# A change to a kernel

A Trainium2 kernel in Tile. Each change is traced through the code before it is run; then its result is given, and at the end why.

## The inputs

From the reference program:

~~~python
D_MODEL = 1024
BATCH = 1
SEQ = 128
DEPTH = 2
DEC_BATCH = 1
DEC_SEQ = 512
PAST_LEN = 128
GRID_W = 64
DIFF_HEADS = 4
DIFF_DH = 64
RET_HEADS = 4
RET_DK = 64
RET_DV = 128
RET_CHUNK = 128
MLA_HEADS = 4
MLA_Q_LORA = 384
MLA_KV_LORA = 256
MLA_NOPE = 128
MLA_ROPE = 64
MLA_V = 128
N_BRANCH = 3
BRANCH_W = 512
D_FF = 4 * D_MODEL
Q_BLOCK = 128
ROT_DIM = 64
ROPE_BASE = 10000.0
EPS = 1e-6
SPLIT_SIZES = (
    DIFF_HEADS * 2 * DIFF_DH,
    DIFF_HEADS * 2 * DIFF_DH,
    DIFF_HEADS * 2 * DIFF_DH,
    RET_HEADS * RET_DK,
    RET_HEADS * RET_DK,
    RET_HEADS * RET_DV,
    RET_HEADS * RET_DV,
    MLA_Q_LORA,
    MLA_KV_LORA,
    MLA_ROPE,
    N_BRANCH * D_MODEL,
)
D_IN = sum(SPLIT_SIZES)
kernel_name = "hybrid_diffretmla_diffusion_step"
F32 = jnp.float32
_first_inputs = setup_inputs
_narrow_inputs = setup_inputs
~~~

The reference program's inputs, by name, type and shape:

~~~text
x_prompt: float32 [1, 128, 1024]
x_sample: float32 [1, 512, 1024]
cache_diff_k: float32 [1, 2, 128, 8, 64]
cache_diff_v: float32 [1, 2, 128, 4, 128]
cache_mla_ckv: float32 [1, 2, 128, 256]
cache_mla_krope: float32 [1, 2, 128, 64]
state_ret: float32 [1, 2, 2, 4, 64, 128]
c: float32 [1, 1024]
c_ctx: float32 [1024]
w_mod: float32 [2, 1024, 6144]
b_mod: float32 [2, 6144]
norm1: float32 [2, 1024]
norm2: float32 [2, 1024]
w_in: float32 [2, 1024, 6848]
diff_qn: float32 [2, 64]
diff_kn: float32 [2, 64]
diff_lambda: float32 [2, 4, 64]
diff_subln: float32 [2, 128]
ret_decay: float32 [2, 2, 4]
ret_gn: float32 [2, 128]
mla_qa_norm: float32 [2, 384]
w_mla_qb: float32 [2, 384, 768]
mla_kva_norm: float32 [2, 256]
w_mla_kvb: float32 [2, 256, 1024]
mla_qn: float32 [2, 192]
mla_kn: float32 [2, 192]
w_branch: float32 [2, 3, 512, 1024]
w_out: float32 [2, 1024, 1024]
w_up: float32 [2, 1024, 4096]
w_down: float32 [2, 4096, 1024]
~~~

## The kernel

This version passes the check below. Parts that the changes do not touch are left out, as marked.

~~~python
from contextlib import ExitStack
import math
import concourse.bass as bass
import concourse.tile as tile
from concourse import mybir
from concourse._compat import with_exitstack
F32 = mybir.dt.float32
F32R = mybir.dt.float32r
AF = mybir.ActivationFunctionType
ALU = mybir.AluOpType
AX = mybir.AxisListType
PSUM = bass.MemoryType.PSUM
# ... lines 13 to 16 left out
T = 640
# ... lines 18 to 23 left out
@with_exitstack
def body(ctx, tc, ins, outs):
    nc = tc.nc
    DEPTH = ins["w_in"].shape[0]
    MUL, ADD, SUB = ALU.mult, ALU.add, ALU.subtract
    const = ctx.enter_context(tc.tile_pool(name="const", bufs=1))
    sb = ctx.enter_context(tc.tile_pool(name="sb", bufs=1))
# ... lines 31 to 37 stand in the diff
    cnt = [0]
    eng = dict(pe=0.0, a=0.0, v=0.0, p=0.0, sp=0.0, dma=0.0)
    LAT = dict(pe=0.2, a=0.146, v=0.114, p=0.12, dma=0.0)
    info = {}
    rel = {k: [0.0] * n for k, n in BUFS.items()}
    fin = [0.0]
# ... lines 44 to 95 left out
    def slot(t, cost):
        for a, b in held:
            if b <= t:
                continue
            if t + cost <= a:
                break
            t = b
        return t
    def begin(e, cost, reads, writes, fast):
        t = max(eng[e], after(e, reads, writes))
        return slot(t, cost) if shares(e, reads, writes, fast) else t
    slow = [27.0, 0.0]
    def est(e, cost, reads, writes, fast=False):
        t = begin(e, cost, reads, writes, fast)
        if shares(e, reads, writes, fast):
            held.append((t, t + cost))
# ... lines 112 to 122 left out
    def dma(out, in_, q="sp"):
        n = 4
        for s in out.shape:
            n *= s
        c = {"sp": 0.5, "p": 1.04, "a": 0.5}[q]
        t0 = max(eng[q], after("dma", [in_], [out]))
        eng[q] = t0 + c
        if n < 65536:
            e = max([e for t, e in sent[-48:] if t <= t0] + [t0 + 1.1]) + n / 360e3
        else:
            e = eng["dma"] = max(eng["dma"], t0 + 1.1) + n / 360e3
            sent.append((t0, e))
        note("dma", e + 0.9, [in_], [out])
        {"sp": nc.sync, "p": nc.gpsimd, "a": nc.scalar}[q].dma_start(out=out, in_=in_)
# ... lines 137 to 139 left out
    def get(tag, shape, dt=F32):
        avail[tag] -= 1
        assert avail[tag] >= 0, tag
        t = alloc(ps if tag in PS else sb, shape, dt, tag, BUFS[tag])
        owner[t.name] = tag
        rel[tag].sort()
        info[t.name] = [rel[tag].pop(0), {}, {}, 0.0]
        return t
    def free(*ts_):
        for t in ts_:
            tag = owner.pop(t.name)
            avail[tag] += 1
            rel[tag].append(info.pop(t.name)[3])
# ... lines 153 to 157 left out
    def need(**kw):
        while not has(kw):
            yield "idle"
# ... lines 161 to 166 left out
    def written(*ts_):
        while any(w > eng["pe"] for t in ts_ for w, _ in info[t.name][1].values()):
            yield "idle"
    def s5(dt=F32R, shape=(128, 2, T)):
        return get("s5", shape, dt)
    class Keys:
# ... lines 173 to 175 left out
        def hl(self, c0, c1, p0=0, p1=128):
# ... lines 177 to 181 left out
        def slot(self, g, c0, c1):
            if c0 >= 640:
                t, c0, c1 = self.x, c0 - 640, c1 - 640
            else:
                t = self.m
            return t[64 * g:64 * g + 64, g, c0:c1], t[64 - 64 * g:128 - 64 * g, g, c0:c1], t[:, g, c0:c1]
        def free(self):
            free(self.m, self.x)
# ... lines 190 to 200 left out
        def free(self):
            free(*self.t)
            if self.x is not None:
                free(self.x)
# ... lines 205 to 245 left out
    def side(gen, first=False):
# ... lines 247 to 249 left out
        else:
            sides.append(s)
# ... lines 252 to 270 left out
    def mm(out, lhsT, rhs, start, stop, beside=False):
        n = rhs.free_size()
        kind = 2 if lhsT.dtype != F32R else int(lhsT.shape[0] == 64)
        cost = max(0.222, n / 600.0) if kind == 2 else max(0.108, n / 2400.0 + 0.0135) + TURN.get((turn[0], kind), 0.0)
        turn[0] = kind
        est("pe", 0.02 if beside else cost, [lhsT, rhs], [out])
        nc.tensor.matmul(out, lhsT, rhs, start=start, stop=stop)
    def mm3(out, a, b, start, stop):
        (ah, al), (bh, bl) = a, b
        mm(out, ah, bh, start, False)
        mm(out, ah, bl, False, False)
        mm(out, al, bh, False, stop)
# ... lines 283 to 303 left out
    def tt(out, in0, in1, op, engs="v"):
        n = out.free_size()
        costs = {"v": c_dve(n)}
        if "p" in engs and not inps(out, in0, in1):
            costs["p"] = 0.15 + 0.0021 * n
        e = choose(costs, [in0, in1], [out])
        est(e, costs[e], [in0, in1], [out])
        (nc.vector if e == "v" else nc.gpsimd).tensor_tensor(out=out, in0=in0, in1=in1, op=op)
# ... lines 312 to 317 left out
    def cp(out, in_, engs="va", scale=None):
        costs = {"v": c_dve(out.free_size(), not inps(in_)), "a": c_act(in_)}
        costs = {e: costs[e] for e in engs}
        e = choose(costs, [in_] + aps(scale), [out], True)
        est(e, costs[e] + 0.05 * bool(aps(scale)), [in_] + aps(scale), [out], True)
        if e == "a":
            nc.scalar.activation(out=out, in_=in_, func=AF.Copy, **({} if scale is None else {"scale": scale}))
        elif scale is None:
            nc.vector.tensor_copy(out, in_)
        else:
            nc.vector.tensor_scalar(out=out, in0=in_, scalar1=scale, scalar2=None, op0=ALU.mult)
    def split(src, h, lo):
        cp(h, src)
        tt(lo, src, h, SUB, "vp")
    def splits(src, h, lo):
        yield "a"
        cp(h, src)
        yield "v"
        tt(lo, src, h, SUB, "vp")
# ... lines 337 to 342 left out
    def square(out, in_):
        if choose({"a": c_act(in_), "v": c_dve(out.free_size())}, [in_], [out]) == "a" or inps(in_):
            act(out, in_, AF.Square)
        else:
            tt(out, in_, in_, MUL)
    def two(a):
        return a.rearrange("p (a b) -> p a b", a=2)
    ident = const.tile([128, 128], F32, name="ident")
    ones = const.tile([128, 128], F32R, name="ones")
    bones = const.tile([128, 128], F32R, name="bones")
    ropeC = const.tile([128, 512], F32, name="ropeC")
    ropeS = const.tile([128, 512], F32, name="ropeS")
    dist = const.tile([128, 896], F32, name="dist")
    posc = const.tile([128, 4], F32, name="posc")
    decb = const.tile([128, 2, 2, 2], F32, name="decb")
    lgn = const.tile([128, 2, 2], F32, name="lgn")
    epst = const.tile([128, 1], F32, name="epst")
    pc = const.tile([128, 58], F32, name="pc")
    bmod = const.tile([128, 96], F32, name="bmod")
    cT = const.tile([128, 8, 32], F32, name="cT")
    modT = const.tile([128, DEPTH, 48, 2], F32, name="modT")
    AB = const.tile([128, DEPTH, 2, 2, 8], F32, name="AB")
    lam = const.tile([128, 2], F32, name="lam")
    lg = const.tile([128, 2, 2, 4], F32, name="lg")
    lgp = const.tile([128, 2, 2, 2], F32, name="lgp")
    cX = const.tile([128, 8, 2], F32, name="cX")
    nlb = const.tile([128, 2, 4], F32, name="nlb")
    decc = const.tile([128, 2, 2, 4], F32, name="decc")
# ... lines 371 to 390 left out
    def add_chunk(src, kt, w, sels):
        nchunk[0] += 1
        for s in sels:
            units.append((nchunk[0] - 1, src, kt, w, s))
    SLOTS = ("R0", "R1", "Mk", "M", "Q0", "Q1", "D0q", "D0k", "D0", "D1q", "D1k", "D1")
    def gat(l, slot):
        return ([2, 2, 0, 0, 8, 0, 0, 2, 2, 0, 2, 6], [2, 2, 0, 0, 8, 0, 2, 2, 0, 0, 2, 6] or [2, 2, 0, 0, 8, 0, 0, 2, 2, 0, 2, 6])[l][SLOTS.index(slot)]
    def plan(l):
        wi = ins["w_in"][l].rearrange("(k p) n -> p k n", p=128)
        def fm(o, n, src=wi, kt=8, k0=0):
            w = 1024 // kt
            for i in range(0, n, w):
                m = min(w, n - i)
                add_chunk(src[:, k0:k0 + kt, o + i:o + i + m], kt, m,
# ... lines 405 to 408 left out
        qb = ins["w_mla_qb"][l].rearrange("(k p) n -> p k n", p=128)
        kvb = ins["w_mla_kvb"][l].rearrange("(k p) n -> p k n", p=128)
        wb = [ins["w_branch"][l, i].rearrange("(k p) n -> p k n", p=128) for i in range(3)]
# ... lines 412 to 422 left out
        def gates(n):
            for _ in range(n // 2):
# ... lines 425 to 436 left out
        for p in range(2):
            qkv(p)
            gates(gat(l, f"Q{p}"))
# ... lines 440 to 448 left out
        wo = ins["w_out"][l].rearrange("(k p) n -> p k n", p=128)
        fm(0, 1024, wo)
        wu = ins["w_up"][l].rearrange("(k p) n -> p k n", p=128)
        wd = ins["w_down"][l].rearrange("(k p) n -> p k n", p=128)
# ... lines 453 to 464 left out
    alts = {2: "pt"}
# ... lines 466 to 470 left out
    def loader():
        for k in range(nchunk[0]):
            yield from need(stg=1)
            _, src, kt, w, _ = first_unit[k]
            t = get("stg", [128, 1024])
            v = t[:, 0:kt * w].rearrange("p (k n) -> p k n", k=kt)
            if isinstance(src, list):
                for i, x in enumerate(src):
                    dma(v[:, :, 64 * i:64 * i + 64], x)
            else:
                dma(v, src)
            staged[k] = (t, v)
            yield "idle"
    def feeder():
        for i, (key, _, kt, w, sel) in enumerate(units):
# ... lines 486 to 536 left out
    def gemm_half(w, xh, xl, kt, evac, c0, c1, ready=None, every=3, box=None):
# ... lines 538 to 542 left out
        for k in range(kt):
            if ready is not None:
                yield from until(lambda: ready(k, c0 // 320))
            for i, (W, X) in enumerate(((wh, xh), (wh, xl), (wl, xh))):
                mm(g, W[:, k, :], X(k)[:, c0:c1], k == 0 and i == 0, k == kt - 1 and i == 2)
# ... lines 548 to 550 left out
        if box is not None and not box:
            yield from need(f=1)
            box.append(ft())
# ... lines 554 to 558 left out
        for c0, c1 in H2:
            yield from gemm_half(w, xh, xl, kt, evac, c0, c1, ready)
        wfree(w)
    def gemm_raw(xh, xl, kt, scale=None):
        w = yield from wget()
        box = []
        for c0, c1 in H2:
            yield from gemm_half(w, xh, xl, kt, lambda g, a, b: cp(box[0][:, a:b], g, scale=scale), c0, c1, box=box)
        wfree(w)
        return box[0]
    def gemm_first(xh, xl, kt, evacs, ready, step=8):
        ws_ = []
        for _ in evacs:
            ws_.append((yield from wget()))
        bs = {}
        for k0 in range(0, kt, step):
            for h, (c0, c1) in enumerate(H2):
                if h not in bs:
                    bs[h] = []
                    for _ in evacs:
                        yield from until(lambda: has({"g": 1}) or (step < kt and has({"tp": 1})))
                        bs[h].append(bank("g" if has({"g": 1}) else "tp"))
                for k in range(k0, k0 + step):
                    yield from until(lambda: ready(k, h))
                    for w, b in zip(ws_, bs[h]):
                        for i, (W, X) in enumerate(((w[0], xh), (w[0], xl), (w[1], xh))):
                            mm(b[:, 0:c1 - c0], W[:, k, :], X(k)[:, c0:c1], k == 0 and i == 0, k == kt - 1 and i == 2)
# ... lines 586 to 593 left out
    def to_raw(r, scale=None, engs="va"):
        def ev(g, c0, c1):
            cp(r[:, c0:c1], g, engs, scale)
        return ev
    def rstd(mat, a, y, n, d, parts=()):
# ... lines 599 to 603 left out
        yield from need(sc=1)
        b = bank("sc")
        for i in range(2):
            if not parts:
                mm(b[:, i, 0:hn], mat[:, :].bitcast(F32), a[:, i * hn:i * hn + hn], True, True)
            for c, m, h, lo in parts:
                c0, c1 = max(c, i * hn), min(c + m, i * hn + hn)
                if c0 < c1:
                    for j, x in enumerate((h, lo)):
                        mm(b[:, i, c0 - i * hn:c1 - i * hn], mat, x[:, c0 - c:c1 - c], j == 0, j == 1)
        pt = b[:, :, 0:hn]
        a, y = a[:, 0:n], y[:, 0:n]
        yield "a"
        act(two(y), pt, AF.Ln, scale=1.0 / d, bias=epst[:, 0:1])
# ... lines 618 to 620 left out
        stt(two(a), pt, d * EPS, two(a), ADD, MUL)
        free(b)
        stt(y, a, 3.0 * d, y, SUB, MUL)
        yield "v"
    def row_sums(p, a, mat, n):
        for t in range(5):
            mm(p[:, n * t:n * t + n], a[:, 128 * t:128 * t + 128], mat, t == 0, t == 4)
    def row_rstd(y, z, n, d, fac, s=None):
# ... lines 629 to 632 left out
        act(a, y, AF.Square)
        yield "v"
        stt(a, z, d * EPS, a, ADD, MUL)
        stt(y, a, 3.0 * d, y, SUB, MUL)
        if s is None:
# ... lines 638 to 643 stand in the diff
            yield "a"
# ... lines 645 to 651 stand in the diff
            h, lo, _ = keys.slot(g, c0, c1)
            yield from splits(src[r], h, lo)
    def rope(x, t, n=NL):
        m = x.shape[0]
        est("v", c_dve(n), [x[:, 0:n]], [t[:, 0:n]])
        nc.vector.stream_shuffle(out=t[:, 0:n], in_=x[:, 0:n], mask=SWAP)
        yield "v"
        tt(x[:, 0:n], x[:, 0:n], ropeC[0:m, 0:n], MUL, "vp")
        tt(t[:, 0:n], t[:, 0:n], ropeS[0:m, 0:n], MUL, "vp")
        yield "v"
        tt(x[:, 0:n], x[:, 0:n], t[:, 0:n], ADD)
        yield "v"
    def conditioning(c_st):
# ... lines 665 to 674 left out
        stt(sg, p0[:, 0:16], 0.0, t1, ALU.min, SUB)
        act(sg, sg, AF.Exp)
        for i in range(2):
            tt(cT[:, :, i], sg[:, 8 * i:8 * i + 8], p0[:, 8 * i:8 * i + 8], MUL)
# ... lines 679 to 686 left out
    def params(brow, rows, rows2):
        yield from until(lambda: "x" in done)
        yield from written(brow, rows)
        yield from need(tp=1)
# ... lines 691 to 694 left out
        cp(bmod, p1[:, 0:96])
        cp(pc[:, 0:32], p1[:, 128:160])
        free(brow, rows, p1)
        done["p"] = 1
        yield from until(lambda: "m" in done)
        dma(ropeC, ins["const_rope"][0], "p")
        dma(ropeS, ins["const_rope"][1], "p")
        dma(posc, ins["const_posc"], "p")
        dma(dist, ins["const_dist"], "p")
        yield from until(lambda: "r" in done)
        yield from written(rows2)
        yield from need(tp=1)
        p1 = bank("tp")
        tr(p1[:, 0:26], rows2[0:26, 0:128], 26)
        yield
        cp(pc[:, 32:58], p1[:, 0:26])
        free(rows2, p1)
# ... lines 712 to 717 left out
        yield from need(f=3)
        dl, pr, tmp = ft(), ft(), ft()
        rd, u, d2, s, s2, acc = (tmp[:, 16 * i:16 * i + 16] for i in range(6))
        dma(dl[:, 0:512], ins["diff_lambda"].rearrange("l a d -> (l a d)").partition_broadcast(128), "p")
        dma(rd, ins["ret_decay"].rearrange("l a h -> (l a h)").partition_broadcast(128), "p")
        yield 6.0
        dv = dl[:, 0:512].rearrange("p (l a b d) -> p l a b d", l=2, a=2, b=2)
        pv = pr[:, 0:256].rearrange("p (l a d) -> p l a d", l=2, a=2)
        for l in range(2):
            tt(pv[:, l], dv[:, l, :, 0, :], dv[:, l, :, 1, :], MUL)
# ... lines 728 to 733 left out
        for l in range(2):
            li = 0.8 - 0.6 * math.exp(-0.3 * l)
            stt(lam[:, l:l + 1], s4[:, 2 * l + 1:2 * l + 2], -li, s4[:, 2 * l:2 * l + 1], ADD, SUB)
# ... lines 737 to 742 left out
        tt(s, u, d2, MUL)
        tt(s2, s, s, MUL)
        nc.vector.memset(acc, 1.0 / 19.0)
        for n in (17, 15, 13, 11, 9, 7, 5, 3, 1):
            tt(acc, acc, s2, MUL)
            ts(acc, acc, 1.0 / n, op0=ADD)
        tt(acc, acc, s, MUL)
# ... lines 750 to 764 left out
    def mod_load(hf, k):
        t = s5(F32, (128, 1024))
        for i, c in ((0, 1024 + 512 * hf), (512, 512 * hf)):
            dma(t[:, i:i + 512], ins["w_mod"][0, 128 * k:128 * k + 128, c:c + 512])
        return t
    def mod_mm(pm, k, t):
        for qd in range(4):
            mm(pm[32 * qd:32 * qd + 32, 0:256], cT[:, k, :], t[:, 256 * qd:256 * qd + 256], k == 0, k == 7, qd > 0)
# ... lines 773 to 786 left out
    def mod_fin(hf, pm):
        yield from need(f=1)
        m = ft()
        cp(m[:, 0:256], pm[:, 0:256])
        free(pm)
        yield "v"
        yield from need(tp=1)
# ... lines 794 to 798 left out
        pv = p2[:, 0:256].rearrange("p (b w q c) -> p b w q c", b=2, w=2, q=2)
        for w in range(2):
# ... lines 801 to 803 left out
            for c in range(2):
                tt(ov[:, :, :, c], pv[:, :, w, :, c], bm, ADD)
            mod_scale(0, t0, 4)
        free(p2)
    def mods(l, a, b, gap, start=lambda: True):
# ... lines 809 to 812 left out
        while todo or q:
            if accs is None:
                yield from need(p=4 - len(q))
                accs = [get("p", [128, T]) for _ in range(2)]
            while todo and len(q) < 2 and has({"p": 1}):
                t0, n, k = todo.pop(0)
                w = get("p", [128, T])
                dma(w[:, 0:128 * n], ins["w_mod"][l, 128 * k:128 * k + 128, 128 * t0:128 * (t0 + n)])
                q.append((t0, n, k, w))
# ... lines 822 to 835 left out
            if k == 7:
# ... lines 837 to 859 left out
                pv = p2[:, 0:2 * n].rearrange("p (j c) -> p j c", c=2)
# ... lines 861 to 902 left out
    def norm(l, which):
        base = 0 if which == 0 else 24
        hs, ts_, ok, shared = [], {}, set(), {}
        def half(b):
# ... lines 907 to 914 left out
            pt = shared["b"][:, b, 0:320]
# ... lines 916 to 926 left out
            for j in range(8):
# ... lines 928 to 936 left out
                tt(t, xt(j)[:, c0:c1], y, MUL, "vp")
# ... lines 938 to 961 left out
    def hl(s, c0=0, c1=T, p0=0, p1=128):
# ... lines 963 to 976 left out
    def softmax_tile(parts, base, n, r):
        yield from need(sc=1, p=1)
        p = get("p", [128, T])
        sc = bank("sc")
        halves = [(b, c1 - c0, parts(base + c0, base + c1)) for b, (c0, c1) in enumerate(H2 if n == T else ((0, n),))]
        last = len(halves[0][2]) - 1
        for i in range(last + 1):
            for b, m, ops in halves:
                mm(sc[:, b, 0:m], *ops[i], i == 0, i == last)
        sv = sc[:, :, 0:320] if n == T else sc[:, 0, 0:n]
# ... lines 987 to 994 left out
        free(sc)
        yield "v"
        return p, sm
    def pv_pair(Ps, v_of, dst):
        grp = ((0, 1), (2, 3), (4,))
        pts = []
        def prep(g):
            yield from need(tp=1, pt=1)
# ... lines 1003 to 1009 left out
            pt = get("pt", [128, 2, 512], F32R)
            pts.append(pt)
            yield from splits(tp[:, 0:n], pt[:, 0, 0:n], pt[:, 1, 0:n])
# ... lines 1013 to 1015 left out
        yield from need(pv=1)
        pb = bank("pv")
        pv = pb[:, 0:256]
        for gi, g in enumerate(grp):
            for i, kt in enumerate(g):
                c = slice(256 * i, 256 * i + 256)
                mm3(pv, v_of(kt), (pts[gi][:, 0, c], pts[gi][:, 1, c]), kt == 0, kt == 4)
# ... lines 1023 to 1027 left out
        dst(pv)
        free(pb)
    def pv_ctx(P, v, dst):
        yield from need(tp=1, pt=1)
        tp = bank("tp")
        tr(tp[:, 0:128], P[:, 0:128])
        free(P)
        pt = get("pt", [128, 2, 512], F32R)
        yield from splits(tp[:, 0:128], pt[:, 0, 0:128], pt[:, 1, 0:128])
        free(tp)
        yield ""
        yield from need(pv=1)
        pb = bank("pv")
        mm3(pb[:, 0:128], v, (pt[:, 0, 0:128], pt[:, 1, 0:128]), True, True)
        free(pt)
# ... lines 1043 to 1045 left out
    def to_cols(o, c0, n):
        return lambda pv: cp(o["t"][:, c0:c0 + n], pv)
    def start_o(o):
        yield from need(o=1)
        o["t"] = get("o", [128, T])
    def mla_scores(hd, qn, qr, ql, R, kn, kro, V):
        a = hd % 2
        pp = slice(64 * a, 64 * a + 64)
        vof = V.of(slice(128 * a, 128 * a + 128))
        o = {}
        def normed(p, sm, n):
            r = small(1)
            est("v", 0.08, [sm], [r])
            nc.vector.reciprocal(r, sm)
            cp(p[:, 0:n], p[:, 0:n], scale=r)
        def parts(qt):
# ... lines 1062 to 1069 stand in the diff
            for qt in (2 * st_, 2 * st_ + 1):
                p, sm = yield from softmax_tile(parts(qt), 0, T, R[:, qt:qt + 1])
                normed(p, sm, T)
                Ps.append(p)
            def go(Ps=Ps, st_=st_, f=fin[0]):
                yield from at(f)
# ... lines 1076 to 1078 left out
            pvq.append(go())
        p, sm = yield from softmax_tile(parts(4), 640, 128, R[:, 4:5])
        kn.free()
        free(qn)
        if a == 1:
            free(qr, ql)
            kro.free()
        normed(p, sm, 128)
        def go2(p=p, f=fin[0]):
            yield from at(f)
            yield from pv_ctx(p, vof(5), to_cols(o, 512, 128))
            if a == 1:
                V.free()
            yield ""
            dma(odram[2][:, hd, :], o["t"])
# ... lines 1094 to 1096 left out
        pvq.append(go2())
    def diff_scores(l, hd, q, ql, R, k, V):
        a = hd % 2
        vof = V.of(slice(128 * a, 128 * a + 128))
        o = {}
        def qtile(qt):
            n = T if qt < 4 else 128
            qc = slice(128 * qt, 128 * qt + 128)
# ... lines 1105 to 1112 stand in the diff
                if g == 0:
                    rs = small(2, "st2", 4)
                    est("v", 0.08, [sms[0]], [rs[:, 0:1]])
                    nc.vector.reciprocal(rs[:, 0:1], sms[0])
                    cp(ps_[0][:, 0:n], ps_[0][:, 0:n], scale=rs[:, 0:1])
# ... lines 1118 to 1123 left out
        for st_ in range(2):
            Ps = []
            for qt in (2 * st_, 2 * st_ + 1):
                Ps.append((yield from qtile(qt)))
# ... lines 1128 to 1132 left out
            pvq.append(go())
        p = yield from qtile(4)
        k.free()
        free(q, ql)
        def go2(p=p, f=fin[0]):
            yield from at(f)
            yield from pv_ctx(p, vof(5), to_cols(o, 512, 128))
            if a == 1:
                V.free()
            side(head_out(o["t"], col(P_SUB(l)), None, 0, hd, fin[0]))
        pvq.append(go2())
    def head_out(raw, gcol, gate, br, hd, f):
        yield from at(f)
        yield from need(t=2, f=int(br == 1))
# ... lines 1147 to 1160 left out
        if br == 1:
            yield from written(gt)
            yield "v"
            tt(raw, raw, gt, MUL, "vp")
# ... lines 1165 to 1167 left out
        if br == 0:
# ... lines 1169 to 1171 left out
            osd[hd] = os_
            yield from splits(raw, osd[hd][:, 0], osd[hd][:, 1])
        yield ""
        if br:
            dma(odram[br][:, hd, :], raw)
        free(raw)
        heads[br] += 1
        heads["n"] += 1
    def ret_head(l, hd, rq, rqs, rql, rks, V, r0s, flag):
        a = hd % 2
        pp = slice(64 * a, 64 * a + 64)
        pr = hd // 2
        vof = V.of(slice(128 * a, 128 * a + 128))
        yield from need(s5=1)
        E = s5(F32, (128, 896))
        ts(E, dist, nlb[:, l, hd:hd + 1])
        yield "v"
        stt(E, dist, lg[:, l, 0, hd:hd + 1], E, MUL, ALU.min)
        yield "a"
        act(E, E, AF.Exp)
        yield from need(p=2)
        qd = get("p", [128, T])
        dec = get("p", [128, T])
        for i in range(2):
            yield "a"
            act(dec[pp, 0:512], dist[pp, 384:896], AF.Exp, bias=decb[pp, l, i, pr:pr + 1],
                scale=lgp[pp, l, 0, pr:pr + 1] if i == 0 else lgn[pp, l, pr:pr + 1])
            yield "v"
            tt(qd[64 * i:64 * i + 64, 0:512], rq[pp, 0:512], dec[pp, 0:512], MUL)
        free(dec)
        if a == 1:
            free(rq)
        yield from need(pt=1)
        qds = get("pt", [128, 2, 512], F32R)
        yield from splits(qd[:, 0:512], qds[:, 0], qds[:, 1])
        free(qd)
        yield ""
        yield from until(lambda: "r0" in flag)
        yield from need(o=1, pv=1)
        raw = get("o", [128, T])
        st_ = {}
        def score(jt):
            yield from need(tp=1, p=1)
            n = 512 if jt < 4 else 128
            j0 = 128 * jt
# ... lines 1217 to 1223 stand in the diff
            tt(A[:, 0:n], sc[:, 0:n], E[:, e0:e0 + n], MUL)
            free(sc)
            yield from need(pt=1)
            As = get("pt", [128, 2, 512], F32R)
            yield from splits(A[:, 0:n], As[:, 0, 0:n], As[:, 1, 0:n])
            free(A)
            st_[jt] = (As, fin[0])
        pb = bank("pv")
        mm3(pb, (r0s[:, 0, hd], r0s[:, 1, hd]), (qds[:, 0], qds[:, 1]), True, False)
        free(qds)
        yield from score(0)
        for jt in range(5):
# ... lines 1236 to 1239 left out
            if jt < 4:
                mm3(pb, vof(jt), (As[:, 0], As[:, 1]), False, jt == 3)
                free(As)
                if jt == 3:
                    yield "a"
                    cp(raw[:, 0:512], pb)
                    free(pb)
                    free(E)
            else:
                yield from need(pv=1)
                pb = bank("pv")
# ... lines 1251 to 1253 left out
                cp(raw[:, 512:640], pb[:, 0:128])
                free(pb)
        if a == 1:
            free(rqs, rql[0], rks)
            V.free()
            if hd == 3:
                free(r0s)
        f = fin[0]
        retn[0] += 1
        yield from until(lambda: "gate" in flag)
        side(head_out(raw, col(P_GN(l)), flag["gate"], 1, hd, f))
    def vgemm(xh, xl, ctx, vc):
        V = Vals(ctx)
# ... lines 1267 to 1269 left out
        for kh in range(2):
            w = yield from wget()
            wh, wl = w[0], w[1]
            for t0, nt in groups:
                if kh == 0:
                    gs[t0] = bank("g")
                g = gs[t0].rearrange("p (b c) -> p b c", b=2)
                for t in range(nt):
                    tk = slice(128 * (t0 + t), 128 * (t0 + t) + 128)
                    for k in range(4):
                        kk = 4 * kh + k
                        mm(g[:, t], xh(kk)[:, tk], wh[:, k], kk == 0 and t == 0, False)
                        mm(g[:, t], xh(kk)[:, tk], wl[:, k], False, False)
                        mm(g[:, t], xl(kk)[:, tk], wh[:, k], False, kk == 7 and t == nt - 1)
                        if k % 2:
                            yield
                if kh:
                    if t0 == 4:
                        cp(vc, g[:, 0])
                    h_, l_ = V.tiles(5 if ctx and t0 == 4 else t0, nt)
                    cp(h_, g[:, 0:nt])
                    tt(l_, g[:, 0:nt], h_, SUB)
# ... lines 1292 to 1294 left out
        return V
    def sig(x, f, times=False):
        yield from at(f)
        yield from need(t=1)
# ... lines 1299 to 1304 left out
        if not times:
            stt(x, x, 0.0, t, ALU.min, SUB)
# ... lines 1307 to 1309 left out
        else:
            stt(t, x, 0.0, t, ALU.min, SUB)
# ... lines 1312 to 1314 left out
            tt(x, x, t, MUL, "vp")
            free(t)
        yield ""
    def layer(l):
# ... lines 1319 to 1330 left out
        def gates(n):
            for _ in range(n):
# ... lines 1333 to 1336 left out
                    dma(gdram[:, 8 * i + t, :], s)
                    free(s)
                    gdone[i] += 1
                side(go())
        flag = {}
        def r0_load():
            yield from need(s5=2)
            r0, r0s = s5(F32, (128, 4, 128)), s5(F32R, (128, 2, 4, 128))
            flag["s"] = r0s
            for a in range(2):
                dma(r0[64 * a:64 * a + 64], ins["state_ret"][0, l, a].rearrange("h d e -> d h e"))
            yield from written(r0)
            yield from splits(r0, r0s[:, 0], r0s[:, 1])
            free(r0)
            flag["r0"] = 1
        def rkv_fin(p, rk, vc, f):
            yield from at(f)
            yield from until(lambda: "g" in done)
            yield from need(tp=1, ost=2)
# ... lines 1356 to 1358 left out
            kd = get("ost", [128, 2, 2, 64])
# ... lines 1360 to 1363 left out
            sto = get("ost", [128, 2, 128])
# ... lines 1365 to 1367 left out
            for a in range(2):
                mm(tp[:, 128 * a:128 * a + 128], kd[:, a].rearrange("p b c -> p (b c)"),
                   vc[:, 128 * a:128 * a + 128], True, True)
            yield "v"
            cp(sto, tp[:, 0:256].rearrange("p (a b) -> p a b", a=2))
# ... lines 1373 to 1377 left out
        for p in range(2):
            if p == 0:
                yield from need(f=2)
                rq, rk = ft(), ft()
                yield from gemm_first(xh, xl, 8, [to_raw(rq), to_raw(rk, 0.125)], hok, 8 if l else 4)
# ... lines 1383 to 1387 left out
            else:
                rq = yield from gemm_raw(xh, xl, 8)
                rk = yield from gemm_raw(xh, xl, 8, 0.125)
            yield from need(s5=2)
            rqs, rks, rql = s5(), s5(), []
            pflag = [{}, {}]
            def rprep(rq=rq, rk=rk, rqs=rqs, rql=rql, rks=rks, pflag=pflag, f=fin[0]):
                yield from at(f)
                yield from need(t=1)
                t = tt_()
                yield from rope(rk, t)
                for g in range(2):
                    r = slice(64 * g, 64 * g + 64)
                    yield from splits(rk[r], rks[r, g], rks[64 - 64 * g:128 - 64 * g, g])
# ... lines 1402 to 1409 stand in the diff
                    x["qk"] = 1
            side(rprep())
            for t in range(2):
                raw = yield from gemm_raw(xh, xl, 8)
                def silu(raw=raw, o=gdram[:, 24 + 2 * p + t, :], x=pflag[t], f=fin[0]):
# ... lines 1415 to 1419 left out
            yield from need(s5=2, m=1)
            vc = get("m", [128, 256])
            V = yield from vgemm(xh, xl, False, vc)
            side(rkv_fin(p, rk, vc, fin[0]))
            for a in range(2):
                def go(a=a, p=p, rq=rq, rqs=rqs, rql=rql, rks=rks, V=V, x=pflag[a]):
                    yield from until(lambda: "qk" in x and "r0" in flag and "g" in done)
                    x["r0"] = 1
                    yield from ret_head(l, 2 * p + a, rq, rqs, rql, rks, V, flag["s"], x)
                pvq.append(go())
            yield from gates(gat(l, f"R{p}"))
        yield from need(m=2)
        ckraw, krraw = get("m", [128, 256]), get("m", [128, 256])
        dma(ckraw, ins["cache_mla_ckv"][0, l])
        dma(krraw[:, 0:64], ins["cache_mla_krope"][0, l])
        yield from need(s5=2, kc=1)
        ckv_s = s5(F32)
        ckv_f = [ckv_s[:, t, :] for t in range(2)]
        ckv_c = get("kc", [128, 2, 128])
# ... lines 1439 to 1441 left out
        def ckv_prep():
# ... lines 1443 to 1447 left out
            tt(q, q, y, ADD, "vp")
# ... lines 1449 to 1451 left out
            yield from need(ost=1)
            ost = get("ost", [128, 256])
            for t in range(2):
# ... lines 1455 to 1463 left out
                cp(ost[:, 128 * t:128 * t + 128], tp[:, 0:128])
                cp(ckv_c[:, t], tp[:, 128:256])
# ... lines 1466 to 1468 left out
            dma(outs[4][0, l], ost[:, 0:256])
            free(ost)
            ready["ckv"] = 1
        side(ckv_prep())
        yield from need(kr=1)
        krt = get("kr", [128, 768])
        kr = krt[0:64]
        def ev_kr(g, c0, c1):
            if c0 == 0:
                cp(kr[:, 0:320], g[0:64])
            else:
                cp(kr[:, 320:512], g[0:64, 0:192])
                cp(kr[:, 640:768], g[0:64, 192:320])
        yield from gemm(xh, xl, 8, ev_kr)
        def kr_prep(f):
            yield from at(f)
            yield from need(tp=1, ost=1)
            tp = bank("tp")
            tr(tp[0:64, 0:128], krraw[:, 0:64])
            tr(tp[:, 128:192], kr[:, 640:768], 64)
            free(krraw)
            ost = get("ost", [128, 256])
            yield "v"
            cp(kr[:, 512:640], tp[0:64, 0:128])
            cp(ost[:, 0:64], tp[:, 128:192])
            free(tp)
            yield "a"
            dma(outs[5][0, l], ost[:, 0:64])
            free(ost)
            act(krt[64:128], kr, AF.Square)
            yield "v"
            ts(kr, kr, col(P_KR(l))[0:64])
# ... lines 1501 to 1503 left out
            yield from rope(kr, t[0:64])
            free(t)
            ready["kr"] = 1
        side(kr_prep(fin[0]))
        yield from gates(gat(l, "Mk"))
        yield from need(f=3)
        qa_f = [ft() for _ in range(3)]
        for t in range(3):
            yield from gemm(xh, xl, 8, to_raw(qa_f[t]))
        yield from need(s5=3)
        qa = [s5() for _ in range(3)]
        qs = small(5, "qs", 2)
        qs2 = small(5, "qs", 2)
        def qa_prep():
# ... lines 1518 to 1520 left out
            for t in (1, 2):
# ... lines 1522 to 1524 left out
                tt(q, q, y, ADD, "vp")
            free(y)
            for t in range(3):
                yield "a"
                g = col(P_QA(l, t))
                cp(qa[t][:, 0], qa_f[t], scale=g)
                yield "v"
                stt(qa[t][:, 1], qa_f[t], g, qa[t][:, 0], MUL, SUB)
# ... lines 1533 to 1541 left out
            tt(qs2, qs, qs, MUL)
# ... lines 1543 to 1545 left out
        def dq_prep(hd, raw, dst, R, f):
# ... lines 1547 to 1552 left out
            yield ""
            yield from need(tp=1)
            p = bank("tp")
            row_sums(p, q, bones[:, 0:128:64].bitcast(F32), 2)
            yield from row_rstd(R, p[:, 0:10], 10, 64, 64.0 ** -0.5)
            free(p)
# ... lines 1559 to 1566 stand in the diff
            f = fin[0]
            yield from at(f)
            ready["d", 0, hd] = 1
        def dk_prep(hd, raw, dst, f):
            yield from at(f)
# ... lines 1572 to 1578 left out
            p = hd // 2
# ... lines 1580 to 1584 left out
            c_ = slice(128 * (hd % 2), 128 * (hd % 2) + 128)
            tr(tp[:, 128:256], state["ckr", p][:, c_])
            yield "v"
            cp(state["dko", p][:, c_], tp[:, 0:128])
# ... lines 1589 to 1597 left out
            if hd % 2 == 1:
                yield ""
                yield from until(lambda: ("d", 1, hd - 1) in ready)
# ... lines 1601 to 1603 left out
            ready["d", 1, hd] = 1
        def dcols(p):
# ... lines 1606 to 1609 left out
            dma(ckr, ins["cache_diff_k"][0, l].rearrange("t g d -> t (g d)")[:, cols_])
            dsts, Rs = [[], []], []
            for which in range(2):
                for t in range(2):
                    raw = yield from gemm_raw(xh, xl, 8)
                    yield from need(s5=1, kc=which)
                    dst = s5() if which == 0 else Keys()
                    if which == 0:
                        Rs.append(small(10, "rd", 8))
# ... lines 1619 to 1621 left out
                    dsts[which].append(dst)
                yield from gates(gat(l, f"D{p}{'qk'[which]}"))
            yield from need(s5=2, vx=1, m=2)
            cv, vc = get("m", [128, 256]), get("m", [128, 256])
            dma(cv, ins["cache_diff_v"][0, l].rearrange("t h d -> t (h d)")[:, 256 * p:256 * p + 256])
            V = yield from vgemm(xh, xl, True, vc)
            def vfin(f):
# ... lines 1629 to 1631 left out
                yield from splits(cv, V.t[0][:, 4], V.t[1][:, 4])
# ... lines 1633 to 1636 left out
            def go(a):
                hd = 2 * p + a
                yield from until(lambda: ("d", 0, hd) in ready and ("d", 1, hd) in ready and ("dv", p) in ready)
                yield from diff_scores(l, hd, dsts[0][a], state["ql", hd], Rs[a], dsts[1][a], V)
            for a in range(2):
                scoreq.append(go(a))
        def qkv(p):
            yield from until(lambda: "ckv" in ready and "kr" in ready)
            yield from need(s5=4, kc=2, vx=1, f=1)
            ckv = [Keys() for _ in range(2)]
# ... lines 1647 to 1651 left out
            V = Vals()
            for t0, nt in ((0, 2), (2, 2), (4, 1), (5, 1)):
# ... lines 1654 to 1656 left out
                for t in range(nt):
                    tk = 128 * (t0 + t)
                    for k in range(2):
                        xh_, xl_ = ckv[k].hl(tk, tk + 128)
                        mm(g[:, t], xh_, wv[0][:, k], k == 0, False)
                        mm(g[:, t], xh_, wv[1][:, k], False, False)
                        mm(g[:, t], xl_, wv[0][:, k], False, k == 1)
                h_, l_ = V.tiles(t0, nt)
                cp(h_, g[:, 0:nt])
                tt(l_, g[:, 0:nt], h_, SUB)
# ... lines 1667 to 1669 left out
            def k_prep(a, r, rx, kn, f):
                yield from at(f)
                pp = slice(64 * a, 64 * a + 64)
# ... lines 1673 to 1677 left out
                tt(q[64:128], q[64:128], krt[64:128], ADD, "vp")
# ... lines 1679 to 1683 left out
                tt(q[pp], kr, y[0:64], MUL, "vp")
# ... lines 1685 to 1687 left out
                for c0, c1 in ((0, 640), (640, 768)):
                    yield from splitk(q[:, c0:c1], kro, c0, c1, (a,))
# ... lines 1690 to 1695 left out
            for a in range(2):
# ... lines 1697 to 1700 left out
                for c0, c1 in ((0, 320), (320, 640), (640, 768)):
# ... lines 1702 to 1706 left out
                    cp(r[:, c0:c1] if c0 < T else rx[:, 0:128], g)
# ... lines 1708 to 1710 left out
                rks_.append((r, rx, fin[0]))
# ... lines 1712 to 1715 left out
            yield from need(s5=3, kc=3)
            kro = Keys()
# ... lines 1718 to 1724 left out
            def ev_rr(g, c0, c1):
                act(sqr[:, c0:c1], g, AF.Square)
                cp(rr[:, c0:c1], g, scale=col(P_QR(l)))
# ... lines 1728 to 1730 left out
            qr = s5()
            qlr = []
            def rr_prep(f):
                yield from at(f)
                yield from need(t=1)
# ... lines 1736 to 1743 stand in the diff
                ready["q", p, 2] = 1
            side(rr_prep(fin[0]))
            def q_prep(a, r, qn, R, f):
                yield from at(f)
                pp = slice(64 * a, 64 * a + 64)
# ... lines 1749 to 1752 left out
                tt(q[pp], q[pp], sqr[pp], ADD, "vp")
                yield "a"
                g = col(P_QN(l))
                cp(qn[:, 0], r, scale=g)
                yield "v"
                stt(qn[:, 1], r, g, qn[:, 0], MUL, SUB)
# ... lines 1759 to 1767 left out
                tt(z, pz[:, 0:5], qs2, MUL)
# ... lines 1769 to 1774 left out
            for a in range(2):
                r = yield from gemm_raw(ah, al, 3)
                yield from need(s5=1)
                qn = s5()
                qns.append(qn)
                Rs.append(small(5, "rm", 4))
                side(q_prep(a, r, qn, Rs[a], fin[0]))
            if p == 1:
                free(*qa)
            def go(a):
                hd = 2 * p + a
# ... lines 1786 to 1788 left out
                yield from mla_scores(hd, qns[a], qr, qlr[0], Rs[a], kns[a], kro, V)
            for a in range(2):
                scoreq.append(go(a))
        def o_load():
            for i in (1, 2, 0):
# ... lines 1794 to 1800 left out
                of = [s5(F32) for _ in range(2)]
# ... lines 1802 to 1805 left out
                for j in range(4):
                    yield from need(s5=1)
                    os_.append(s5())
# ... lines 1809 to 1813 left out
        def g_load():
            for i in (1, 2, 0):
                yield from until(lambda: gdone[i] == 8)
                for t in range(8):
# ... lines 1818 to 1821 left out
                    gq.append(s)
                    yield 0.5
        yield from gates(gat(l, "M"))
        for p in range(2):
            yield from qkv(p)
            yield from gates(gat(l, f"Q{p}"))
# ... lines 1828 to 1843 left out
        def m_fin(t, s, c0, c1, f):
            yield from at(f)
            a = acc[t // 2][:, t % 2, c0:c1]
            tt(a, a, s[:, c0:c1], ADD, "vp")
# ... lines 1848 to 1854 left out
            cp(m[:, 0, c0:c1], a)
            yield "v"
            tt(m[:, 1, c0:c1], a, m[:, 0, c0:c1], SUB, "vp")
# ... lines 1858 to 1864 left out
        for i in (1, 2, 0):
# ... lines 1866 to 1869 left out
            for t in range(8):
                if i == 1 and t % 2 == 0:
                    yield from need(s5=1)
                    acc.append(s5(F32))
# ... lines 1874 to 1982 left out
        yield from need(s5=1)
# ... lines 1984 to 2044 left out
        ld.append([mod_load(1, k) for k in range(8)])
# ... lines 2046 to 2100 left out
def _constants():
# ... lines 2102 to 2113 left out
    dist = (np.arange(896)[None, :] - 384 - np.arange(128)[:, None]).astype(f)
# ... lines 2115 to 2117 left out
def kernel(**inputs):
# ... lines 2119 to 2131 left out
    for i, shape in enumerate(_out_shapes(named["w_in"].shape[0])):
        outs.append(nc.dram_tensor(f"out_{i}_dram", shape, _mybir.dt.float32, kind="ExternalOutput").ap())
# ... lines 2134 to 2137 left out
~~~

## The check

Each version is built for the chip and then run in the instruction-level simulator with its race detector on. The run must end, and the outputs must be finite and agree with the reference within bounds. A version can fail by a data race, a semaphore race, a deadlock, NaN or inf, wrong values, a read of memory that it has not written, or a refusal by the build. The simulator fills memory that was never written with NaN and refuses most reads of bytes that still belong to an earlier tile. Tile gives a tile its slot at its first write; tiles of one tag take their slots in the order in which the code first writes them, while other ready work may be reordered; a deadlock over slots is found when the kernel is built.

## Change 1, to the kernel above

~~~diff
--- before.py
+++ after.py
@@ -31,7 +31,7 @@
     ps = ctx.enter_context(tc.tile_pool(name="ps", bufs=1, space=PSUM))
     dr = ctx.enter_context(tc.tile_pool(name="dr", bufs=1, space=DRAM))
     BUFS = {"s5": 20, "kc": 5, "vx": 2, "f": 7, "t": 3, "p": 5, "pt": 2, "w": 2, "stg": 2, "kr": 1, "m": 4,
-            "o": 2, "ost": 2, "g": 3, "sc": 1, "tp": 2, "pv": 1}
+            "o": 2, "q": 3, "ost": 2, "g": 3, "sc": 1, "tp": 2, "pv": 1}
     PS = ("g", "sc", "tp", "pv")
     avail = dict(BUFS)
     owner = {}
@@ -638,6 +638,7 @@
             ts(y, y, FAC[d] * fac)
         else:
             stt(y, y, FAC[d] * fac, s, MUL, MUL)
+    DUPDMA = False
     def split2(src, Q, ql):
         for g in range(2):
             r = slice(64 * g, 64 * g + 64)
@@ -645,7 +646,12 @@
             cp(Q[r, g], src[r])
             cp(Q[64 - 64 * g:128 - 64 * g, g], src[r])
             yield "v"
-            tt(ql[r], src[r], Q[r, g], SUB, "vp")
+            tt(ql[r, g], src[r], Q[r, g], SUB, "vp")
+            if DUPDMA:
+                dma(ql[64 - 64 * g:128 - 64 * g, g], ql[r, g])
+            else:
+                yield "a"
+                cp(ql[64 - 64 * g:128 - 64 * g, g], ql[r, g])
     def splitk(src, keys, c0, c1, gs=(0, 1)):
         for g in gs:
             r = slice(64 * g, 64 * g + 64)
@@ -1062,8 +1068,8 @@
             q = slice(128 * qt, 128 * qt + 128)
             def at_(c0, c1):
                 kh, kl = kn.hl(c0, c1)
-                rh, _, r2 = kro.slot(a, c0, c1)
-                return [(qn[:, 0, q], kh), (qn[:, 0, q], kl), (qn[:, 1, q], kh), (qr[:, a, q], r2), (ql[pp, q], rh)]
+                r2 = kro.slot(a, c0, c1)[2]
+                return [(qn[:, 0, q], kh), (qn[:, 0, q], kl), (qn[:, 1, q], kh), (qr[:, a, q], r2), (ql[:, a, q], r2)]
             return at_
         for st_ in range(2):
             Ps = []
@@ -1105,8 +1111,8 @@
             ps_, sms = [], []
             for g in range(2):
                 def parts(c0, c1):
-                    kh, _, k2 = k.slot(g, c0, c1)
-                    return [(q[:, g, qc], k2), (ql[64 * g:64 * g + 64, qc], kh)]
+                    k2 = k.slot(g, c0, c1)[2]
+                    return [(q[:, g, qc], k2), (ql[:, g, qc], k2)]
                 p, sm = yield from softmax_tile(parts, 0 if qt < 4 else 640, n, R[:, 2 * qt + g:2 * qt + g + 1])
                 ps_.append(p)
                 sms.append(sm)
@@ -1217,7 +1223,7 @@
             i0 = 0 if jt < 4 else 512
             sc = bank("tp")
             mm(sc[:, 0:n], rks[:, a, j0:j0 + 128], rqs[:, a, i0:i0 + n], True, False)
-            mm(sc[:, 0:n], rks[pp, a, j0:j0 + 128], rql[0][pp, i0:i0 + n], False, True)
+            mm(sc[:, 0:n], rks[:, a, j0:j0 + 128], rql[0][:, a, i0:i0 + n], False, True)
             A = get("p", [128, T])
             yield "v"
             e0 = 384 - j0 if jt < 4 else 384
@@ -1402,8 +1408,8 @@
                 yield "v"
                 yield from rope(rq, t)
                 free(t)
-                yield from need(f=1)
-                rql.append(get("f", [128, T], F32R))
+                yield from need(q=1)
+                rql.append(get("q", [128, 2, T], F32R))
                 yield from split2(rq, rqs, rql[0])
                 yield ""
                 for x in pflag:
@@ -1559,8 +1565,8 @@
             yield "v"
             yield from rope(raw, q)
             free(q)
-            yield from need(f=1)
-            ql = get("f", [128, T], F32R)
+            yield from need(q=1)
+            ql = get("q", [128, 2, T], F32R)
             state["ql", hd] = ql
             yield from split2(raw, dst, ql)
             free(raw)
@@ -1736,8 +1742,8 @@
                 t = tt_()
                 yield from rope(rr, t)
                 free(t)
-                yield from need(f=1)
-                qlr.append(get("f", [128, T], F32R))
+                yield from need(q=1)
+                qlr.append(get("q", [128, 2, T], F32R))
                 yield from split2(rr, qr, qlr[0])
                 free(rr)
                 yield ""
~~~

### Trace

1. The diff, hunk by hunk.
- `BUFS`: a new SBUF tag `"q": 3`; every other count, `f` at 7 among them, stays.
- `DUPDMA = False`: a Python constant ahead of `split2`.
- `split2`: `ql` becomes `ql[r, g]`, and a copy to the other 64 partitions of half `g` is added.
- `mla_scores.parts`: the last pair becomes `(ql[:, a, q], r2)`, 128 partitions.
- `diff_scores.parts`: the last pair becomes `(ql[:, g, qc], k2)`.
- `ret_head.score`: the second matmul contracts over 128 partitions, into the same `tp` bank.
- `rprep`, `dq_prep`, `rr_prep`: `get("f", [128, T], F32R)` becomes `get("q", [128, 2, T], F32R)`, gated by `need(q=1)`.

2. Bytes first, because `sb` has `bufs=1` and `get` passes `BUFS[tag]` as the slot count. A `q` tile is 2 x 640 x 4 = 5120 bytes per partition, and three slots are 15360 bytes. No count falls in exchange: `f` keeps 7 slots of 2560 bytes. Growth is 15 KiB per partition, so a total is needed.

3. Tags whose shapes are printed, in bytes per partition:
- `s5`, (128, 2, T): 20 x 5120 = 102400.
- `f`, [128, T]: 7 x 2560 = 17920.
- `p`, [128, T]: 5 x 2560 = 12800.
- `pt`, [128, 2, 512]: 2 x 4096 = 8192.
- `stg`, [128, 1024]: 2 x 4096 = 8192.
- `kr`, [128, 768]: 3072.
- `m`, [128, 256]: 4 x 1024 = 4096.
- `o`, [128, T]: 2 x 2560 = 5120.
- `ost`, 256 floats: 2 x 1024 = 2048.
- `kc`, [128, 2, 128]: 5 x 1024 = 5120.
The sum is 168960.

4. The `const` pool as printed. `ident`, `ones`, `bones` are 1536; `ropeC`, `ropeS` 4096; `dist` 3584; `cT` 1024; `modT` 2 x 48 x 2 x 4 = 768; `bmod` 384; `AB` 256; `pc` 232. The ten remaining small tiles are 16 + 32 + 16 + 4 + 8 + 64 + 32 + 64 + 32 + 64 = 332. Total: 12212. Together with step 3: 181172.

5. Tags whose allocation is left out are `w`, `t`, `vx` and those of `small`. For `w`, can a bound be had? `gemm_first` calls `wget` once per evacuator before any `wfree`, with two evacuators for `rq` and `rk`, and reads `w[0]` and `w[1]` with k up to 7 and 128 columns. Two weights in use against two `w` slots points to hi and lo in one slot: 2 x 1024 x 4 = 8192 bytes, 16384 for two. The code that allocates `w` is not visible, so this is an inference. For `t`, `tt_()` supplies the `rope` scratch, and `rope` touches `t[:, 0:n]`; `kr_prep` and `k_prep` suggest up to 768 columns. Taking only the 512 columns of `ropeC`, `t` is 3 x 2048 = 6144.

6. Totals without the change: 181172 + 16384 + 6144 = 203700. With 768 columns in `t` (9216) and `vx` at two tiles of [128, 2, 256] (4096) it is about 210868. The Trainium skill's SBUF page gives 224 KiB active per partition, less 16 KiB of descriptor scratch, about 208 KiB or 212992 bytes. The old version fits, with roughly 2 to 9 KiB over. The kernel issues DMAs from `nc.gpsimd`, which is the path that scratch serves.

7. With the change: the low total is 203700 + 15360 = 219060, and the likelier one 226228. Both are above 212992, by 6068 and 13236 bytes. Is the low one really low? It gives `vx` and the small tags nothing. The one figure that could pull it under is `w`: at 4096 per slot the low total is 210868, which would fit before `vx`, but the likelier sizes still give 218036. Halving `w` would also need the two simultaneous hi/lo pairs of `gemm_first` stored elsewhere, which nothing printed provides. So the space for `q` appears not to exist. The lines that set up the core in `kernel` are left out, so a smaller scratch cannot be excluded.

8. Remaining places: values. For g = 0, `split2` writes `ql[0:64, 0]` by the subtraction and `ql[64:128, 0]` by the copy; for g = 1, rows 64:128 and then 0:64 of half 1. All 128 partitions of both halves are written before any score reads them, and Tile orders the copy behind the subtraction on the same tile. `Keys.slot` puts hi on rows 64g and lo on the other 64, so `ql[:, g]` against `k2` gives ql·kh + ql·kl. The former product was ql·kh, and the added term belongs to the exact product. `rks` is filled in that layout by `splits(rk[r], rks[r, g], rks[64 - 64 * g:128 - 64 * g, g])`, so the retention matmul gains the same harmless term.

9. Operands: the new copy reads 64 partitions at 64g and writes 64 at the opposite offset. It has one SBUF input, so the two-input quadrant hazard of the vector engine does not arise. Matmul operands are now both F32R over 128 partitions from partition 0. In `mm`, `kind` follows the dtype and the shape of `lhsT` and alters the cost estimate. The accumulation flags are untouched.

10. Can three `q` slots starve? Takers are `rql` per retention pair, `qlr` per MLA pair, and `ql` per differential head. Releases are `free(rqs, rql[0], rks)`, `free(qr, ql)` and `free(q, ql)`, and `free` finds the tag through `owner`. A differential pair takes 2, and an MLA holder needs 1 of 3 and ends without asking for another. A waiting `need(q=1)` idles a side generator while older scores drain, so no cycle is visible. `pp` remains defined and used in `ret_head`.

11. Weighing: the arithmetic and ordering hold, and slot starvation shows no cycle. The space growth is met in the build, and it does not depend on the schedule. The forecast is that the build refuses the kernel for lack of SBUF space; the doubt lies in the unseen sizes of `w`, `t` and `vx` and in the scratch setting.

Verdict before the run: the build refuses it (chance of passing: 24 in 100).

### Result

The version was refused by the build.

~~~text
ValueError: Not enough space for pool "sb" with 210.8125 kb per partition, max_allocated=0 in MemoryType.SB. There was 195.8125 kb per partition left
  Pool allocated at kernel.py:30
  line 2141, in kernel: body(tc, aps, outs)
~~~

## Trying a fix

Steps 2 and 7 found it: three "q" slots of 5120 bytes add exactly the 15 kb by which the requested 210.8125 kb exceeds the 195.8125 kb left. A repair must recover 15360 bytes; reusing "s5", whose tiles have the same size, and trading two idle "f" slots does that.

~~~diff
--- before.py
+++ after.py
@@ -31,6 +31,6 @@
     ps = ctx.enter_context(tc.tile_pool(name="ps", bufs=1, space=PSUM))
     dr = ctx.enter_context(tc.tile_pool(name="dr", bufs=1, space=DRAM))
-    BUFS = {"s5": 20, "kc": 5, "vx": 2, "f": 7, "t": 3, "p": 5, "pt": 2, "w": 2, "stg": 2, "kr": 1, "m": 4,
-            "o": 2, "q": 3, "ost": 2, "g": 3, "sc": 1, "tp": 2, "pv": 1}
+    BUFS = {"s5": 20, "kc": 5, "vx": 2, "f": 5, "t": 3, "p": 5, "pt": 2, "w": 2, "stg": 2, "kr": 1, "m": 4,
+            "o": 2, "q": 1, "ost": 2, "g": 3, "sc": 1, "tp": 2, "pv": 1}
     PS = ("g", "sc", "tp", "pv")
     avail = dict(BUFS)
@@ -1409,6 +1409,6 @@
                 yield from rope(rq, t)
                 free(t)
-                yield from need(q=1)
-                rql.append(get("q", [128, 2, T], F32R))
+                yield from need(s5=2)
+                rql.append(s5())
                 yield from split2(rq, rqs, rql[0])
                 yield ""
@@ -1566,6 +1566,6 @@
             yield from rope(raw, q)
             free(q)
-            yield from need(q=1)
-            ql = get("q", [128, 2, T], F32R)
+            yield from need(s5=1)
+            ql = s5()
             state["ql", hd] = ql
             yield from split2(raw, dst, ql)
~~~

The pool total returns to 195.8125 kb: one "q" slot adds 5120 bytes and two fewer "f" slots remove 5120. Retention and differential tiles borrow "s5"; only the two MLA pairs share "q", in turn. The risk is starvation: left-out code may take more than five "f" tiles, or "s5" may run dry. Waiting for two "s5" slots in `rprep` leaves one for `E`. The space fault should be gone, but the schedule is uncertain. Chance of passing: 50 in 100.

The patched version passed the check.

The run confirms that the pool fits and the schedule completes in the simulator; the patched version was not run on a chip. It cures the fault for the check and keeps the 128-partition products. It gives up two `f` slots. That these were "idle" was a guess at left-out lines. "leaves one for `E`" is too strong: `need(s5=2)` reserves nothing. Neither that wait nor the new counts were tested alone.

## Why change 1 failed

The old pool already filled its space completely, so any net growth is refused. Each tag takes its slot count times the size of its largest tile: `get` hands `BUFS[tag]` to the pool as the slot count, and slots of different tags are not shared. A new tag is therefore paid for in full even where its tiles replace users of `f`. Borrowing an existing tag adds no bytes if the tile is no larger than that tag's largest and the count stays, but it adds demand on that tag's slots.

On a chip. The build refuses this version, so no program exists and nothing reaches a chip.

The trace in hindsight. The forecast was right. Step 2's 15360 bytes decided it, together with step 7's comparison.

Step 6 is false in "roughly 2 to 9 KiB over": the old pool needed 195.8125 KiB and had 195.8125, so nothing was over. Step 7's excesses of 6068 and 13236 bytes were estimates; the message gives 15360.

The sums in steps 3 and 4, 168960 and 12212, recount correctly. Step 5 guessed `w` and `t` from left-out lines, with step 6 supplying the larger figure for `t` and the one for `vx`. The message leaves 200512 - 168960 = 31552 bytes for them and the small tags; 16384, 9216 and 4096 come to 29696, which is consistent with that and does not prove each size. The refusal settles the doubt about the scratch setting. Step 10's absence of a slot cycle with three `q` slots was not run: the patched version has one `q` slot, five `f` slots and more takers of `s5`.

To carry over. When a change adds a pool tag, or raises a tag's slot count or its largest tile, add the growth in slots times bytes, subtract what other tags give up, and set the net against the spare space; a nearly full SBUF pool may have none.
